# Splitting the store of one output matrix between the sync and gpsimd DMA queues, with filler transfers and two new completion semaphores

A Trainium2 kernel in Tile, reviewed for correctness before it was run.

## The reference

~~~python
import numpy as np
def setup_inputs():
    batch, m, k, n = 16, 512, 512, 512
    return {
        "a": np.random.randn(batch, m, k).astype(np.float32),
        "b": np.random.randn(batch, n, k).astype(np.float32),
    }
def reference(a: np.ndarray, b: np.ndarray) -> np.ndarray:
    return np.matmul(a, b.transpose(0, 2, 1)).astype(np.float32)
import numpy as _np_drawn
_drawn = setup_inputs
def setup_inputs():
    _np_drawn.random.seed(41569602)
    return _drawn()
~~~

## The kernel before

This version passed the check below.

~~~python
from contextlib import ExitStack
import concourse.bass as bass
import concourse.tile as tile
from concourse import bass_utils, mybir
from concourse._compat import with_exitstack
from concourse.masks import make_identity
@with_exitstack
def kernel_body(
    ctx: ExitStack,
    tc: tile.TileContext,
    a: bass.AP,
    b: bass.AP,
    out: bass.AP,
):
    nc = tc.nc
    P = 128
    batch, M, K = a.shape
    _, N, _ = b.shape
    J = M // P
    KO = K // P
    HP = P // 2
    HK = K // 2
    pairs = batch // 2
    f32 = mybir.dt.float32
    bf16 = mybir.dt.bfloat16
    NL = 7
    NO = 7
    def sbuf(name, shape, dtype):
        return ctx.enter_context(nc.sbuf_tensor(name, shape, dtype))
    def sem(name):
        return tc.alloc_semaphore(name)
    with tc.tile_critical(no_gpsimd_drain=True):
        ident = sbuf("ident", [P, P], bf16)
        one = sbuf("one", [P, 1], f32)
        ld = sbuf("ld", [P, NL, 2 * J, K], f32)
        ha, wa, hb, wb = (
            sbuf(name, [P, 2 * J, HK], bf16) for name in ("ha", "wa", "hb", "wb")
        )
        ta = sbuf("ta", [P, KO, 2 * J * P], bf16)
        tb = sbuf("tb", [P, KO, 2 * J * P], bf16)
        ob = sbuf("ob", [P, NO, J, N], f32)
        tp = ctx.enter_context(nc.psum_tensor("tp", [P, 4, 2 * J, P], bf16))
        ps = ctx.enter_context(nc.psum_tensor("ps", [P, 4, N], f32))
        s_set = sem("s_set")
        s_ld = [sem(f"s_ld{i}") for i in range(NL)]
        s_st = [sem(f"s_st{i}") for i in range(NO)]
        s_go = sem("s_go")
        s_wa = sem("s_wa")
        s_wb = sem("s_wb")
        s_ca = sem("s_ca")
        s_cb = sem("s_cb")
        s_da = sem("s_da")
        s_ta = sem("s_ta")
        s_tb = sem("s_tb")
        s_ea = sem("s_ea")
        s_eb = sem("s_eb")
        s_mm = sem("s_mm")
        s_pv = sem("s_pv")
        s_out = sem("s_out")
        nc.gpsimd.memset(ident[:], 0.0).then_inc(s_set, 1)
        nc.gpsimd.wait_ge(s_set, 1)
        nc.gpsimd.affine_select(
            out=ident[:], in_=ident[:], compare_op=mybir.AluOpType.not_equal, fill=1.0,
            base=0, pattern=[[-1, P]], channel_multiplier=1,
        ).then_inc(s_set, 1)
        def load(n, engine):
            u, slot = n // 2, n % NL
            src = (a if n % 2 == 0 else b)[2 * u:2 * u + 2].rearrange(
                "e (p j) k -> (e p) j k", j=2 * J
            )
            engine.dma_start(ld[:, slot], src).then_inc(s_ld[slot], 16)
        def landed(n):
            return s_st[n % NO], 16 * (n // NO + 1)
        def store(n, lo=0, hi=J):
            return nc.sync.dma_start(
                out[n].rearrange("(p j) n -> p j n", j=J)[:, lo:hi], ob[:, n % NO, lo:hi]
            )
        load(0, nc.scalar)
        load(1, nc.sync)
        for n in range(2, NL):
            load(n, nc.scalar)
        for n in range(2 * pairs):
            nc.gpsimd.wait_ge(s_ld[n % NL], 16 * (n // NL + 1)).then_inc(s_go, 1)
        nc.sync.wait_ge(s_ld[0], 32)
        for n in range(batch):
            nc.sync.wait_ge(s_out, n + 1)
            store(n, hi=J if n < batch - 1 else J - 1).then_inc(landed(n)[0], 16)
        def taker(engine):
            return lambda s, n: engine.wait_ge(s, n).then_inc(s, -n)
        dve = nc.vector.engine
        take = taker(nc.vector)
        nc.vector.nop().then_inc(s_eb, 2)
        nc.vector.nop().then_inc(s_da, 1)
        nc.vector.wait_ge(s_set, 2)
        with nc.Fori(0, pairs, engines=[dve]) as u:
            for x, (h, w, s_c, s_w) in enumerate(
                ((ha, wa, s_ca, s_wa), (hb, wb, s_cb, s_wb))
            ):
                src = ld[:, bass.ds((u * 2 + x) % NL, 1)].rearrange("p o j k -> p (o j) k")
                take(s_go, 1)
                if x == 0:
                    take(s_da, 1)
                nc.vector.tensor_copy(out=h[:, :J, :], in_=src[:, :J, :HK])
                nc.vector.tensor_copy(
                    out=h[:, J:, :], in_=src[:, J:, :HK]
                ).then_inc(s_c, 1)
                nc.vector.tensor_copy(out=w[:], in_=src[:, :, HK:]).then_inc(s_w, 1)
            for ko in range(KO):
                if ko == 0:
                    take(s_wa, 1)
                    take(s_da, 1)
                    nc.vector.tensor_copy(out=ha[:], in_=wa[:]).then_inc(s_ca, 1)
                take(s_tb, 1)
                if ko == 1:
                    take(s_wb, 1)
                    nc.vector.tensor_copy(out=hb[:], in_=wb[:]).then_inc(s_cb, 1)
                nc.vector.tensor_copy(
                    out=tb[:, ko, :],
                    in_=tp[:, 2 + ko % 2].rearrange("k j p -> k (j p)"),
                ).then_inc(s_eb, 1)
        act = nc.scalar.engine
        nc.scalar.nop().then_inc(s_ea, 2)
        nc.scalar.copy(out=one[:], in_=nc.const_aps.tensor(1.0, (P, 1), f32))
        for u in range(pairs):
            for ko in range(KO):
                nc.scalar.wait_ge(s_ta, KO * u + ko + 1)
                for e in range(2):
                    c = nc.scalar.copy(
                        out=ta[:, ko, e * J * P:(e + 1) * J * P].rearrange(
                            "k (j p h) -> k j p h", j=J, h=2
                        ),
                        in_=tp[:, ko % 2, :, e * HP:(e + 1) * HP].rearrange(
                            "k (h j) p -> k j p h", h=2
                        ),
                    )
                c.then_inc(s_ea, 1)
            for n in (2 * u + NL, 2 * u + NL + 1):
                if n < 2 * pairs:
                    load(n, nc.scalar)
            for e in range(2):
                n = 2 * u + e
                if n >= NO:
                    nc.scalar.wait_ge(*landed(n - NO))
                for j in range(J):
                    nc.scalar.wait_ge(s_mm, J * n + j + 1)
                    c = nc.scalar.copy(
                        out=ob[:, n % NO, j, :].rearrange("m (p j) -> m p j", j=2 * J),
                        in_=ps[:, j, :].rearrange("m (j p) -> m p j", j=2 * J),
                    )
                    if e == 0:
                        c.then_inc(s_pv, 1)
                    elif j in (0, J - 1):
                        c.then_inc(s_out, 1)
        pe = nc.tensor.engine
        take = taker(nc.tensor)
        with nc.Fori(0, pairs, engines=[pe]):
            with nc.Fori(0, 2, engines=[pe]):
                for x, (h, s_c, s_t, s_e) in enumerate(
                    ((ha, s_ca, s_ta, s_ea), (hb, s_cb, s_tb, s_eb))
                ):
                    take(s_c, 1)
                    for g in range(2):
                        take(s_e, 1)
                        for j in range(2 * J):
                            t = nc.tensor.transpose(
                                tp[:, 2 * x + g, j, :], h[:, j, g * P:(g + 1) * P], ident[:]
                            )
                            if x == 1 and g == 0 and j == 0:
                                t.then_inc(s_da, 1)
                        t.then_inc(s_t, 1)
            for e in range(2):
                for jj in range(0, J, 2):
                    if e == 1:
                        take(s_pv, 2)
                    for kk in range(0, KO, 2):
                        for j in (jj, jj + 1):
                            for ko in (kk, kk + 1):
                                if (e, jj, j) == (0, 0, 0) and ko >= 2:
                                    nc.tensor.wait_ge(s_ea, ko - 1)
                                    nc.tensor.wait_ge(s_eb, ko - 1)
                                t = nc.tensor.matmul(
                                    ps[:, j, :],
                                    ta[:, ko, (e * J + j) * P:(e * J + j + 1) * P],
                                    tb[:, ko, :].rearrange("k (j p) -> k j p", j=2 * J)[
                                        :, :, e * HP:(e + 1) * HP
                                    ],
                                    start=(ko == 0),
                                    stop=(ko == KO - 1),
                                )
                            if kk == KO - 2:
                                t.then_inc(s_mm, 1)
    with tc.tile_critical(sync_engine=act, no_gpsimd_drain=True):
        for n in range(batch - NO, batch):
            nc.scalar.wait_ge(*landed(n))
    waits = nc.cur_bb.bb.instructions[-1]
    last = store(batch - 1, lo=J - 1)
    tc.add_manual_dep(
        last.ins,
        waits.name,
        mybir.DependencyInfo(mybir.DependencyClass.NoSync, mybir.DependencyReason.DATA),
        reason="order of issue",
    )
_INS = ['a', 'b']
_OUTS = [((16, 512, 512), 'float32')]
def kernel(**inputs):
    import numpy as _np
    import concourse.bacc as _bacc
    import concourse.tile as _tile
    from concourse import mybir as _mybir
    from concourse.bass_utils import run_bass_kernel_spmd as _run
    nc = _bacc.Bacc("TRN2", target_bir_lowering=False, num_devices=1)
    arrays, args = {}, []
    for name in _INS:
        a = _np.ascontiguousarray(inputs[name])
        if a.dtype.kind in "iu":
            a = a.astype(_np.int64)
        arrays[f"in_{name}_dram"] = a
        args.append(nc.dram_tensor(f"in_{name}_dram", a.shape, _mybir.dt.from_np(a.dtype), kind="ExternalInput").ap())
    for i, (shape, dtype) in enumerate(_OUTS):
        dt = _mybir.dt.from_np(_np.dtype(dtype))
        args.append(nc.dram_tensor(f"out_{i}_dram", shape, dt, kind="ExternalOutput").ap())
    with _tile.TileContext(nc) as tc:
        kernel_body(tc, *args)
    r = _run(nc, [arrays], core_ids=[0])
    got = tuple(r.results[0][f"out_{i}_dram"] for i in range(len(_OUTS)))
    return got[0]
~~~

## The change

The store of output 11 is broken into pieces so that its data spreads over the DMA engines in a chosen way near the end of the kernel. Rows 1 and 2 of every partition stay in one sync store. Rows 0 and 3 are cut by partition range, some pieces issued from sync and some from gpsimd. Each gpsimd round issues a five-partition filler load into `turn`, then a three-partition and an eight-partition store. Together these make sixteen shares, so the software queue's engine cursor returns to its start each round. Two new semaphores, `s_x` and `s_y`, let ACT wait for all the pieces before the kernel ends.

~~~diff
--- before.py
+++ after.py
@@ -24,8 +24,9 @@
     f32 = mybir.dt.float32
     bf16 = mybir.dt.bfloat16
     NL = 7
     NO = 7
+    X = 11
     def sbuf(name, shape, dtype):
         return ctx.enter_context(nc.sbuf_tensor(name, shape, dtype))
     def sem(name):
         return tc.alloc_semaphore(name)
@@ -38,8 +39,9 @@
         )
         ta = sbuf("ta", [P, KO, 2 * J * P], bf16)
         tb = sbuf("tb", [P, KO, 2 * J * P], bf16)
         ob = sbuf("ob", [P, NO, J, N], f32)
+        turn = sbuf("turn", [P, 2, 16], f32)
         tp = ctx.enter_context(nc.psum_tensor("tp", [P, 4, 2 * J, P], bf16))
         ps = ctx.enter_context(nc.psum_tensor("ps", [P, 4, N], f32))
         s_set = sem("s_set")
         s_ld = [sem(f"s_ld{i}") for i in range(NL)]
@@ -56,8 +58,10 @@
         s_eb = sem("s_eb")
         s_mm = sem("s_mm")
         s_pv = sem("s_pv")
         s_out = sem("s_out")
+        s_x = sem("s_x")
+        s_y = sem("s_y")
         nc.gpsimd.memset(ident[:], 0.0).then_inc(s_set, 1)
         nc.gpsimd.wait_ge(s_set, 1)
         nc.gpsimd.affine_select(
             out=ident[:], in_=ident[:], compare_op=mybir.AluOpType.not_equal, fill=1.0,
@@ -70,22 +74,37 @@
             )
             engine.dma_start(ld[:, slot], src).then_inc(s_ld[slot], 16)
         def landed(n):
             return s_st[n % NO], 16 * (n // NO + 1)
-        def store(n, lo=0, hi=J):
-            return nc.sync.dma_start(
-                out[n].rearrange("(p j) n -> p j n", j=J)[:, lo:hi], ob[:, n % NO, lo:hi]
+        def store(n, lo=0, hi=J, step=1, part=slice(0, P), engine=nc.sync):
+            rows = slice(lo, hi, step)
+            return engine.dma_start(
+                out[n].rearrange("(p j) n -> p j n", j=J)[part, rows], ob[part, n % NO, rows]
             )
         load(0, nc.scalar)
         load(1, nc.sync)
         for n in range(2, NL):
             load(n, nc.scalar)
         for n in range(2 * pairs):
             nc.gpsimd.wait_ge(s_ld[n % NL], 16 * (n // NL + 1)).then_inc(s_go, 1)
+        nc.gpsimd.wait_ge(s_out, X + 1)
+        for i in range(4):
+            nc.gpsimd.dma_start(
+                turn[:5], a[0, :5, :64].rearrange("p (x k) -> p x k", x=2)[:, :, :16]
+            ).then_inc(s_y, 16)
+            for part in (slice(20 + i, 32, 4), slice(96 + i, P, 4)):
+                store(X, step=J - 1, part=part, engine=nc.gpsimd).then_inc(s_y, 16)
         nc.sync.wait_ge(s_ld[0], 32)
         for n in range(batch):
             nc.sync.wait_ge(s_out, n + 1)
-            store(n, hi=J if n < batch - 1 else J - 1).then_inc(landed(n)[0], 16)
+            if n != X:
+                store(n, hi=J if n < batch - 1 else J - 1).then_inc(landed(n)[0], 16)
+                continue
+            store(n, lo=1, hi=J - 1).then_inc(landed(n)[0], 16)
+            store(n, step=J - 1, part=slice(32, 96)).then_inc(s_x, 16)
+            for i in range(4):
+                store(n, step=J - 1, part=slice(i, 16, 4)).then_inc(s_x, 16)
+            store(n, step=J - 1, part=slice(16, 20)).then_inc(s_x, 16)
         def taker(engine):
             return lambda s, n: engine.wait_ge(s, n).then_inc(s, -n)
         dve = nc.vector.engine
         take = taker(nc.vector)
@@ -189,8 +208,10 @@
                                 )
                             if kk == KO - 2:
                                 t.then_inc(s_mm, 1)
     with tc.tile_critical(sync_engine=act, no_gpsimd_drain=True):
+        nc.scalar.wait_ge(s_x, 16 * 6)
+        nc.scalar.wait_ge(s_y, 16 * 12)
         for n in range(batch - NO, batch):
             nc.scalar.wait_ge(*landed(n))
     waits = nc.cur_bb.bb.instructions[-1]
     last = store(batch - 1, lo=J - 1)
~~~

## The check

The check is the build for the chip, then a run in the instruction-level simulator with its race detector on. The run must end, and the outputs must be finite and agree with the reference within bounds. The ways it can end:

A. it passes
B. a data race: two accesses to the same memory (SBUF, PSUM or DRAM) that nothing orders, a PSUM bank conflict among them
C. a semaphore race: a wait that different increments can meet, or an increment or clear that is not ordered with a wait and can change what the wait sees
D. deadlock or hang: instructions wait on each other for ever, whether the build finds the cycle, the simulator stops, or the run times out
E. NaN or inf turns up in an output or on the way
F. wrong values: finite, but they differ from the reference by more than the check allows
G. a read of memory that was never written or still holds another tile's data, or an access out of bounds
H. the build refuses the kernel: no space, an operand or instruction that the hardware rules do not allow, or a check of the builder such as low-precision accumulation
I. the chip stops the program with an error

## The review, before the run

**Coverage of output 11.** `store(n, lo=1, hi=J - 1)` writes rows 1 and 2 on all partitions. `step=J - 1` gives `slice(0, 4, 3)`, which is rows 0 and 3. Sync takes partitions 32–95, then `slice(i, 16, 4)` for i = 0..3 (0–15), then 16–19. Gpsimd takes `slice(20 + i, 32, 4)` (20–31) and `slice(96 + i, P, 4)` (96–127). Every row is written once, and the DRAM destinations are disjoint when compared exactly. A detector that compared bounding ranges would see interleaving, but the exact bytes do not meet.

**Producer of `ob`.** ACT raises `s_out` at e = 1 for j = 0 and j = 3, so it reaches 12 after the last copy of n = 11. Sync waits `n + 1` = 12 and gpsimd waits `X + 1` = 12. `s_out` is never decremented, so two waiters are safe.

**Slot reuse.** n = 11 uses `ob` slot 4. The next user would be n = 18, which does not exist, so nothing overwrites the slot under the slower pieces.

**Counts.**
- `s_st[4]` gets 16 from n = 4 and 16 from the middle-row store of n = 11. `landed(11)` asks for 32.
- `s_x` gets 1 + 4 + 1 = 6 increments of 16, and the wait is `16 * 6`.
- `s_y` gets 4 × 3 = 12 increments of 16, and the wait is `16 * 12`.
- Both new waits need the full total, so partial increments from different DMAs cannot satisfy them early.

**Progress.** Gpsimd blocks on `s_out` only after all sixteen `s_go` increments have been issued. Neither the loads nor ACT wait on the gpsimd stores before the final critical section. No cycle appears.

**Space and shapes.** SBUF use per partition is about 114688 (`ld`) + 16384 (`ha`, `wa`, `hb`, `wb`) + 16384 (`ta`, `tb`) + 57344 (`ob`) + 256 + 4 + 128 (`turn`), or 205188 bytes. That is under the roughly 208 KiB usable. The filler source is `[5, 2, 32]` cut to `[5, 2, 16]`, which matches `turn[:5]`, and both sides are f32, so there is no cast. The stores use a partition step of 4 in dim 0. For DMAs the documented hazard is a partition step in a later dim, so this looks legal, though it is new here.

**Uninitialised reads and numerics.** `turn` is never read. The arithmetic, PSUM use and matmul schedule are unchanged.

**The filler buffer.** This is the place that deserves the least trust:

`nc.gpsimd.dma_start(turn[:5], a[0, :5, :64]...).then_inc(s_y, 16)`

It runs four times, and all four trips write the same bytes: partitions 0–4, 128 bytes each. The loop has no wait between trips. The only wait on `s_y` is `nc.scalar.wait_ge(s_y, 16 * 12)`, on another engine after all twelve transfers. Trip 1's write can therefore be in flight while trip 0's write is unfinished.

For these writes, sharing the gpsimd queue orders only the issue. The Trainium skill's "DMA: Bandwidth & Descriptors" says that two DMAs through one engine and queue are not ordered in their writes, and that only the completion semaphore orders them. The shares 5 + 3 + 8 = 16 put each filler on the same engines again, but that does not order the writes either.

All four write identical values and nobody reads them, so the outputs would be correct. A race detector judges ordering rather than values, however, and this is an unordered write after write in SBUF. A separate slice per trip, for example five different partitions each time, would remove the overlap. The version escapes only if the detector treats one software queue as finishing in order.

**Remaining doubts.** `engine=nc.sync` is bound when `store` is defined, inside the critical section, and used again outside it. It should be the same engine object. Strided partition slices might meet a builder check.

Chances: A 33, B 54, C 2, D 2, E 0, F 1, G 1, H 6, I 1.

Forecast: B.

## The result

The version failed with a data race.

~~~text
RaceCondition: Single-core race (core 0)
WRITE(turn) without proper synchronization with prior op WRITE(turn) that updates s_y to 16, but this WRITE only waited on s_y >= 0. Both are SDMA packets (numbered per (queue, engine) ring, over the whole run, in the order their producers registered them): prior is packets on SWDGE queue 0 (qPoolDynamic) engines 0,1,2,3,4 (#0 on engine 0); current is packets on SWDGE queue 0 (qPoolDynamic) engines 0,1,2,3,4 (#3 on engine 0): same ring (engine 0), but no packet from #0 up to (not including) #3 carries DMB or WB, and a bit on the later packet itself orders nothing before it. Remedy: DMB or WB o [cut]
Prior Instruction I-86 :  PL DMACopy wait:S[s_out]>=12 out=[dt.float32@turn_set:[[32, 5], [16, 2], [1, 16]]] in=[dt.float32@in_a_dram_set:[[512, 5], [32, 2], [1, 16]]] queue=qPoolDynamic mode=Copy oob_is_err=True cce_op=AluOpType.bypass single_packet=False ant_dge_precooked=False  update:S[s_y]+=16
Current Instruction I-89 :  PL DMACopy out=[dt.float32@turn_set:[[32, 5], [16, 2], [1, 16]]] in=[dt.float32@in_a_dram_set:[[512, 5], [32, 2], [1, 16]]] queue=qPoolDynamic mode=Copy oob_is_err=True cce_op=AluOpType.bypass single_packet=False ant_dge_precooked=False  update:S[s_y]+=16
~~~

## The repair

A later version passed the same check. Against the failing version:

~~~diff
--- before.py
+++ after.py
@@ -40,7 +40,7 @@
         ta = sbuf("ta", [P, KO, 2 * J * P], bf16)
         tb = sbuf("tb", [P, KO, 2 * J * P], bf16)
         ob = sbuf("ob", [P, NO, J, N], f32)
-        turn = sbuf("turn", [P, 2, 16], f32)
+        turn = sbuf("turn", [P, 4, 2, 16], f32)
         tp = ctx.enter_context(nc.psum_tensor("tp", [P, 4, 2 * J, P], bf16))
         ps = ctx.enter_context(nc.psum_tensor("ps", [P, 4, N], f32))
         s_set = sem("s_set")
@@ -89,7 +89,7 @@
         nc.gpsimd.wait_ge(s_out, X + 1)
         for i in range(4):
             nc.gpsimd.dma_start(
-                turn[:5], a[0, :5, :64].rearrange("p (x k) -> p x k", x=2)[:, :, :16]
+                turn[:5, i], a[0, :5, :64].rearrange("p (x k) -> p x k", x=2)[:, :, :16]
             ).then_inc(s_y, 16)
             for part in (slice(20 + i, 32, 4), slice(96 + i, P, 4)):
                 store(X, step=J - 1, part=part, engine=nc.gpsimd).then_inc(s_y, 16)
~~~

## Which parts matter

Each of these was run through the same check:

- only the part of the repair at lines 43 to 43 (from `turn = sbuf("turn", [P, 2, 16], f32)`) of the failing version: was refused by the build ("AssertionError: in_.size() = 160, out.size() = 640 in_.shape = (5, 2, 16), out.shape = (5, 4, 2, 16) /   line 244, in kernel: kernel_body(tc, *args) /   line 91, in kernel_body: nc.gpsimd.dma_start(")
- only the part of the repair at lines 92 to 92 (from `turn[:5], a[0, :5, :64].rearrange("p (x k) -> p x k", x=2)[:, :, :16]`) of the failing version: was refused by the build ("AssertionError: in_.size() = 160, out.size() = 80 in_.shape = (5, 2, 16), out.shape = (5, 16) /   line 244, in kernel: kernel_body(tc, *args) /   line 91, in kernel_body: nc.gpsimd.dma_start(")

## Why

**The fault.** The gpsimd loop `for i in range(4):` begins each trip with a load into `turn[:5], a[0, :5, :64].rearrange("p (x k) -> p x k", x=2)[:, :, :16]`. Nothing in that destination depends on `i`, so all four trips write the same bytes: partitions 0 to 4, 2 × 16 f32, 128 bytes each.

Each load does `.then_inc(s_y, 16)`, but gpsimd never waits on `s_y`. The only wait is `nc.scalar.wait_ge(s_y, 16 * 12)`, on ACT, after all twelve transfers. The gpsimd instruction before the loop waits on `s_out`, which says that the stores' source is ready and nothing about earlier fillers.

**How the message comes about.** Each trip issues three DMAs: one filler and two stores. The prior instruction I-86 carries `wait:S[s_out]>=12`, which is `X + 1`, so it is the filler of trip 0. I-89 stands three instructions later with the same `out` pattern, so it is the filler of trip 1.

To be ordered by a semaphore, I-89 would have to follow a wait for I-86's increment. The tool says that it "only waited on s_y >= 0", meaning no wait at all.

The shares are 5 + 3 + 8 = 16. By the documented round-robin cursor the second filler therefore starts on the same engine as the first. The report agrees: both use engines 0,1,2,3,4 of SWDGE queue 0. Sharing a ring did not help, because no packet between them carries a barrier: "same ring (engine 0), but no packet from #0 up to (not including) #3 carries DMB or WB". The Trainium skill's "DMA: Bandwidth & Descriptors" states the same rule: descriptors in one engine's queue start in order, but a later one may finish its write first, and the order a kernel author has is a wait for the completion semaphore's full increment.

The step from #0 to #3 fits three DMAs that each leave one packet on engine 0, the completion write included. That reading is an inference.

**The repair.** `turn = sbuf("turn", [P, 4, 2, 16], f32)` gives the buffer four slots, and `turn[:5, i]` sends each trip to its own slot. The four writes become disjoint, so no order between them is needed. This cures the conflict rather than hiding it. It adds no wait, and the transfer shape stays `[5, 2, 16]`.

The runs of parts show that neither line works alone. With the larger buffer only, `turn[:5]` is (5, 4, 2, 16) against a source of (5, 2, 16). With the index only, `turn[:5, i]` is (5, 16). Both were refused by the build, so these runs say nothing separate about the race; they show that the two lines form one change.

**What was not involved.** The split of output 11, the `s_x` and `s_y` totals, the strided partition slices and the final waits are unchanged in the version that passed.

**Another way, not run.** A gpsimd wait for `s_y` to reach 48·i before trip i's filler would order the writes. It would also make each round wait for the one before to land.

**What stays open.** The tool reported one pair. The later fillers have the same form, but no run lists them. Nor does any run show whether the placement of shares gains time.

## On a chip

Probably no wrong output: by the code, all four fillers copy the same input bytes and nothing reads `turn`, so either order of landing leaves the same contents. The missing order is nonetheless real on the chip by the skill's DMA page, so the same pattern with differing data or a reader could leave stale or mixed bytes. No chip run is shown.

## The review in hindsight

The forecast was right, and for the right lines. The deciding step was comparing the filler's destination across trips: "all four trips write the same bytes: partitions 0–4, 128 bytes each." The review then looked for a wait between trips and found only ACT's wait on `16 * 12`.

It also closed the usual escape by noting that the 5 + 3 + 8 = 16 shares return each filler to the same engines, "but that does not order the writes either." The tool's text about the shared ring says exactly this.

It kept apart the question of values, which are identical, from the question of order, which the detector judges. The other doubts, the strided partition slices and the reused `engine=nc.sync` default, are settled by the later version, which passed with both in place.

## What to carry to other kernels

When a loop issues DMAs whose data nobody needs, such as fillers, check their destinations across trips like any other buffer. Two DMA writes to the same bytes must be ordered, for example by a wait on the first one's completion semaphore, at a count that other DMAs in flight on that semaphore cannot fill, before the second is issued, even when the values are equal. One queue, or the same engines within it, is no substitute. A wait on another engine after the loop orders the end of the kernel, not one trip against the next; a separate slot per trip removes the need to order those writes against each other.
